# A change to a kernel

A Trainium2 kernel in raw Bass. Each change is traced through the code before it is run; then its result is given, and at the end why.

## The inputs

From the reference program:

~~~python
D_MODEL = 2048
BATCH = 1
SEQ = 256
DEPTH = 1
HEAD_DIM = 128
N_ATTN_HEADS = 8
ATTN_W = N_ATTN_HEADS * HEAD_DIM
DILATED_PATTERNS = ((128, 1), (512, 4), (2048, 16))
BAND_BLOCK = 128
N_GLA_HEADS = 4
GLA_DK = 128
GLA_DV = 256
GLA_KW = N_GLA_HEADS * GLA_DK
GLA_VW = N_GLA_HEADS * GLA_DV
GLA_GATE_RANK = 16
GLA_TAU = 16.0
GLA_CHUNK = 64
MIX_COLS = 3 * ATTN_W + 2 * GLA_KW + 2 * GLA_VW + GLA_GATE_RANK
N_MEM = 256
N_XATTN_HEADS = 4
XATTN_W = N_XATTN_HEADS * HEAD_DIM
D_FF = 5632
ROPE_THETA = 10000.0
EPS = 1e-6
NEG = -1e30
DEPTH_2 = 2
N_REC = (DEPTH_2 + 1) // 2
N_ATT = DEPTH_2 // 2
RG_WIDTH = 2048
RG_HEADS = 8
RG_BLOCK = RG_WIDTH // RG_HEADS
CONV_WIDTH = 4
RG_C = 8.0
HG_HEADS = 16
HG_DK = 128
HG_DV = 128
HG_QK = HG_HEADS * HG_DK
HG_WIDTH = HG_HEADS * HG_DV
HG_CHUNK = 64
REC_IN = 2 * RG_WIDTH + 2 * HG_QK + 2 * HG_WIDTH
REC_OUT = RG_WIDTH + HG_WIDTH
ATT_HEADS = 8
ATT_DH = 128
ATT_QK = ATT_HEADS * 2 * ATT_DH
ATT_WIDTH = ATT_HEADS * 2 * ATT_DH
def setup_inputs(seed=0):
    out = dict(first_inputs(seed))
    for name, value in second_inputs(seed + 1).items():
        if name != "x":
            out[name + "_2"] = value
    return out
def setup_inputs(seed=0):
    import zlib
    import numpy as np
    out = dict(_drawn_inputs(seed))
    spreads = {}
    factors = {'ffn1_norm': 4.544,
     'mix_norm': 2.842,
     'attn_q_norm': 8.0,
     'attn_k_norm': 8.0,
     'gla_b_gate2': 8.0,
     'gla_out_norm': 6.604,
     'xattn_norm': 8.0,
     'mem_norm': 8.0,
     'xattn_q_norm': 8.0,
     'xattn_k_norm': 8.0,
     'ffn2_norm': 6.631,
     'rec_norm_2': 8.0,
     'rg_conv_b_2': 3.827,
     'rg_b_gate_a_2': 8.0,
     'rg_b_gate_x_2': 8.0,
     'hg_out_norm_2': 8.0,
     'att_norm_2': 8.0,
     'att_q_norm_2': 8.0,
     'att_k_norm_2': 8.0,
     'att_sub_norm_2': 8.0}
    for name, (base, spread) in spreads.items():
        noise = np.random.default_rng([zlib.crc32(name.encode()), seed]).standard_normal(out[name].shape)
        drawn = base * np.exp(spread * noise) if base else spread * noise
        out[name] = __import__('jax').numpy.asarray(drawn.astype(out[name].dtype))
    for name, factor in factors.items():
        out[name] = (out[name] * factor).astype(out[name].dtype)
    return out
~~~

## The kernel

This version passes the check below. Parts that the changes do not touch are left out, as marked.

~~~python
from contextlib import ExitStack
import concourse.bass as bass
import numpy as np
from concourse import mybir
F32 = mybir.dt.float32
F32R = mybir.dt.float32r
I32 = mybir.dt.int32
ACT = mybir.ActivationFunctionType
ALU = mybir.AluOpType
AX = mybir.AxisListType
P = 128
S = 256
NB = S // P
D = 2048
KD = D // P
# ... lines 16 to 18 left out
RING = 4
UT = 8
# ... lines 21 to 25 left out
COLS = {}
# ... lines 27 to 63 left out
def block_kernel(nc, w, t_in, out):
    ctx = ExitStack()
    with ctx:
# ... lines 67 to 70 left out
        raw = [sb(f"w_raw{s}", [P, UT * P]) for s in range(RING)]
        wh = [sb(f"w_high{s}", [P, UT * P], F32R) for s in range(RING)]
        wl = [sb(f"w_low{s}", [P, UT * P], F32R) for s in range(RING)]
        X = sb("residual", [P, KD, S])
        XN = sb("normed", [P, KD, 2 * S], F32R)
        Y = sb("mixed", [P, KD, 2 * S], F32R)
        part_ = sb("parts", [P, 2, S])
# ... lines 78 to 102 left out
        R = sb("rstd_spread", [P, S])
# ... lines 104 to 108 left out
        gw = sb("gate_weights", [P, UT * P])
# ... lines 110 to 117 left out
        wgr_h, wgr_l = (Y[:, KD - 1, n * S:(n + 1) * S].rearrange("p (k c) -> p k c", k=KD) for n in range(2))
# ... lines 119 to 137 left out
        bank = [ctx.enter_context(nc.psum_tensor(f"bank{b}", [P, 512], F32)) for b in range(8)]
        gemm = bank[0:2]
        p_sum, p_bc, p_a, p_b, p_t, p_o = bank[2:]
        four = [*gemm, p_a, p_b]
        rec_banks = (p_bc, p_o)
        token_banks = [(gemm[0], gemm[1]), (p_b, p_o)]
        scores, mixes = (*gemm, p_bc, p_o), (p_bc, p_o, p_t, p_sum)
# ... lines 145 to 157 left out
        part_ready, evacuated = sem("part_ready"), sem("evacuated")
# ... lines 159 to 195 left out
            place[name] = (q, g, units, groups)
            q, g = q + units // RING, g + groups
        names = list(place)
        down = [n for n in names if n.startswith("dn")]
        halves = {f"{n}{half}": (n, half - 1) for n in ("wout", "rouA", "rouB", "aout") for half in (1, 2)}
        adds = [n for n in names if n in down or n in halves or n == "xo"]
        def added(name):
            return KD * (adds.index(name) + 1)
        def tiles(name):
            return PARTS["abc".index(name[3])] // 2 if name in down else UT
        def hidden(name):
            return sum(PARTS) * (name[2] == "2") + sum(PARTS[:"abc".index(name[3])])
        def after(name):
            k = names.index(name) + 1
            return tiles(names[k]) if k < len(names) else None
        NORMED = {"up1a": 0, "mixa": 1, "memk": 2, "xq": 3, "up2a": 4, "rg": 5, "att": 6}
        GAINS = ["ffn1_norm", "mix_norm", "mem_norm", "xattn_norm", "ffn2_norm", "rec_norm_2", "att_norm_2"]
        CHUNKED = {"up1a": 0, "memk": 1}
        SQUARED = {"mixa": 0, "xq": 1, "up2a": 2, "rg": 3, "att": 4}
        TOKENS = ("mixa", "att", "memk", "xq")
        SPREADS = {"up1a": 0, "mixa": 1, "up2a": 2, "rg": 3}
        PREPARES = {names[names.index(n) - 1]: n for n in ("mixa", "up2a", "rg", "att")}
        SQUARES = PREPARES | {"wout2": "xq"}
        takes, at = {}, 0
        for n in names:
            takes[n] = place[n][1] - at
            if n not in adds:
                at += place[n][3]
        AT_A = {0: [(("values", 0), 1), (("score", 1), 1)], 2: [(("mix", 0), 1)], 3: [(("store", 0), 1), (("weigh", 1), 1)],
                6: [(("turn", 1), 1)], 8: [(("mix", 1), 1), (("rope0", 0), 0), (("sum0", 0), 0)], 9: [(("store", 1), 1), (("rope1", 0), 0)],
                10: [(("sum1", 0), 0)], 11: [(("scale", 0), 0)], 13: [(("face", 0), 0)], 14: [(("score", 0), 0)],
                16: [(("rope0", 1), 0), (("sum0", 1), 0)], 17: [(("rope1", 1), 0)], 18: [(("weigh", 0), 0)], 19: [(("sum1", 1), 0)],
                20: [(("turn", 0), 0)], 21: [(("scale", 1), 0)], 23: [(("face", 1), 0)]}
        AT_D = {0: [("values", 1), ("weigh", 1)], 3: [("turn", 1)], 5: [("mix", 1)], 6: [("norm", 1)],
                8: [("gate", 1), ("rope0", 0), ("sum0", 0), ("rope1", 0)], 9: [("sum1", 0)], 10: [("oturn", 1)], 11: [("scale", 0), ("store", 1)],
                12: [("face", 0)], 14: [("score", 0)]}
        AT_G = {0: [("values", 1), (4, 1)], 1: [(5, 1)], 2: [(6, 1)], 3: [(7, 1)], 4: [(8, 1)], 6: [("mix", 1)],
                7: [("norm", 1), ("prepare", 0)], 8: [("gate", 1)], 9: [(0, 0), (1, 0)], 10: [("oturn", 1), (2, 0)],
                11: [("store", 1), (3, 0)]}
        AT_H = {0: [("values", 1), (7, 1)], 1: [(8, 1)], 3: [("mix", 1)], 4: [("norm", 1)], 5: [("gate", 1)], 7: [("oturn", 1)],
                8: [("prepare", 0)], 9: [("store", 1)], 10: [(0, 0), (1, 0)]}
        AT_H |= {j: [(j - 9, 0)] for j in range(11, 16)}
        AT_R = {0: [("gates", 1)], 1: [("powers", 1)], 3: [("root", 1)], 4: [("conv", 0)], 5: [("scan", 1)]}
        def left(table, n, slots):
            steps = {}
            for e in range(max(back for at_slot in table.values() for _, back in at_slot)):
                for j in range(slots):
                    steps[e * slots + j] = [(step, n + e - back) for step, back in table.get(j, [])
                                            if 0 <= n + e - back < n]
            return steps
        GATES = {1: [("gains", 0)], 5: [("table", 0)], 9: [("rank", 0)], 11: [("gate", 0)], 13: [("log", 0)]}
        TABLE = {1: [("gains", 0)], 5: [("table", 0)]}
        PAIRS = HEADS_A // 2
        CARRIED = left(AT_A, 2, 24)
# ... lines 250 to 255 stand in the diff
        def k_of(t, wide):
            return 2 + t if wide else 2 * t + 1
        def by_kind(x, wide):
            return x.rearrange("p (k t) d -> p k t d", k=2) if wide else x.rearrange("p (t k) d -> p t k d", k=2)
        def for_both(x, wide):
            return x.unsqueeze(2).broadcast_to([P, 2, 2, x.shape[2]]) if wide else \
                x.unsqueeze(1).broadcast_to([P, 2, 2, x.shape[2]])
        FEATURES = {"gla": 4, "hg": 8, "rg": 8}
        def rec_end(it, heads):
            if heads == 1:
                return it * 12 + (place["gla"][0] * RING + 12)
            return (it - HEADS_G) * 16 + (place["hg"][0] * RING + 16)
        def head_columns(heads):
            return [(b, n, slice(n * S // heads, (n + 1) * S // heads)) for b in range(NB) for n in range(heads)]
        def qk_banks(it, wide):
            return token_banks[1] if wide else token_banks[(it // 2 + it % 2) % 2]
        def v_banks(it, wide):
            return token_banks[0] if wide else token_banks[it // 2]
        def qk_end(it, wide):
            if wide:
                return (it - PAIRS) * 16 + (place["att"][0] * RING + 8)
            return place["mixa"][0] * RING + it // 2 * 24 + it % 2 * 8 + 8
        def v_end(it, wide):
            if wide:
                return (it - PAIRS) * 16 + (place["att"][0] * RING + 16)
            return place["mixa"][0] * RING + it // 2 * 24 + 24
        def schedule(table, n, j, head, run):
            for step, back in table.get(j, []):
                h = head - back
                if isinstance(h, int) and not 0 <= h < n:
                    continue
                run(step, h)
        block = ctx.enter_context(nc.Block())
        @block.sync
        def _(sp):
            def load(qq, slot, src, width, free=True):
                if free:
                    sp.wait_ge(wl_done, qq * RING + (slot - RING + 1))
                sp.dma_start(raw[slot][:, 0:width], src).then_inc(w_in[slot], 16)
            def load_tokens(qq, slot, src, k0):
                sp.wait_ge(wl_done, qq * RING + (slot - RING + 1))
                sp.dma_start(raw[slot][:, :].rearrange("p (n c) -> p n c", n=4),
                             src[:, :, k0 * P:(k0 + 2) * P].rearrange("n p c -> p n c")).then_inc(w_in[slot], 16)
            def load_heads(qq, dst, src, slot, done=w_in):
                sp.wait_ge(wl_done, qq * RING + (slot - RING + 1))
                sp.dma_start(dst.rearrange("p (n c) -> p n c", c=2 * P), src.rearrange("n p c -> p n c")).then_inc(done[slot], 16)
            def load_mixer():
                src = w["mixa"].rearrange("(h t f) p c -> h t f p c", t=3, f=2)
                for u in range(48):
                    sb_, g, m = u // 24, u // 8 % 3, u % 8
                    k0 = m % 4 * 2 * P
                    qq, slot = place["mixa"][0] + u // RING, u % RING
                    if g == 2:
                        load_heads(qq, raw[slot][:, :], src[4 * sb_:4 * sb_ + 4, 2, m // 4, :, k0:k0 + 2 * P], slot)
                        continue
                    for n, done in enumerate((w_in, w_more)):
                        load_heads(qq, raw[slot][:, n * 4 * P:(n + 1) * 4 * P],
                                   src[4 * sb_ + 2 * g + n, 0:2, m // 4, :, k0:k0 + 2 * P], slot, done)
# ... lines 314 to 321 left out
            def load_gla():
                src = w["gla"].rearrange("(i t f) p c -> i t f p c", t=6, f=2)
                for i in range(HEADS_G):
                    for u in range(12):
                        qq = i * 3 + place["gla"][0] + u // RING
                        if u < FEATURES["gla"]:
                            load(qq, u % RING, src[i, u // 2, u % 2], UT * P)
# ... lines 329 to 331 left out
            def load_hg():
                src = w["hg"].rearrange("(i t f) p c -> i t f p c", t=8, f=2)
                with sp.Fori(0, HEADS_H // 2) as i:
                    for u in range(16):
                        qq, slot = i * 4 + (place["hg"][0] + u // RING), u % RING
                        if u < FEATURES["hg"]:
                            load(qq, slot, src[i, 2 + u // 2, u % 2], UT * P)
# ... lines 339 to 341 left out
                        sp.wait_ge(wl_done, qq * RING + (slot - RING + 1))
                        for n, done in ((1, w_more), (0, w_in)):
                            sp.dma_start(raw[slot][:, n * 4 * P:(n + 1) * 4 * P].rearrange("p (n c) -> p n c", c=2 * P),
                                         src[i, 6 * n:6 * n + 2, m // 4, :, k0:k0 + 2 * P].rearrange("n p c -> p n c")
                                         ).then_inc(done[slot], 16)
# ... lines 347 to 358 left out
                    row = 8 if name == "memv" else 0
                    for j in range(units):
                        load_tokens(q0 + j // RING, j % RING, src[row + j // RING:row + 8:2], 2 * (j % RING))
                    continue
                if name == "mixa":
                    load_mixer()
                    continue
                if name == "att":
                    load_last()
                    continue
                if name == "gla":
                    load_gla()
                    continue
                if name == "hg":
                    load_hg()
                    continue
                if q0 == 0:
                    load_x(0)
                    sp.dma_start(vec[:, :], t_in["vec"]).then_inc(vec_in, 16)
                    load(0, 0, src[0], width, free=False)
                    load_x(1)
                    load(0, 1, src[2], width, free=False)
                    load_x(2)
                    load_x(3)
                    load(0, 2, src[1], width, free=False)
                    load(0, 3, src[3], width, free=False)
                    for s in range(RING):
                        load(1, s, src[RING + s], width)
                    sp.dma_start(con[:, :], t_in["con"]).then_inc(con_in, 16)
                    first = 2
                elif name == "dn1a":
                    sp.dma_start(level_mask[:, :, :], t_in["masks"]).then_inc(loaded, 16)
                    sp.dma_start(wglr[:, :, :], t_in["wglr"]).then_inc(loaded, 16)
                    sp.dma_start(wg2[:, :], t_in["wg2"]).then_inc(loaded, 16)
                elif name in NORMED:
                    for s in range(RING):
                        load(q0, s, src[OPENING[s]], width)
                    first = 1
                if name in halves:
                    def load_half(i):
                        for s in range(RING):
                            load(i + q0, s, src[i * 2 * RING + (4 * (s // 2) + 2 * halves[name][1] + s % 2)], width)
                    if name == "wout2":
                        load_half(0)
                        load_mem()
                        first = 1
                    with sp.Fori(first, units // RING) as i:
                        load_half(i)
                    continue
                with sp.Fori(first, units // RING) as i:
                    for s in range(RING):
                        load(i + q0, s, src[i * RING + s], width)
            for n in range(4):
                sp.wait_ge(x_done, KD * (len(adds) - 1) + 4 * (n + 1))
                sp.dma_start(out[:, 4 * n:4 * n + 4, :], X[:, 4 * n:4 * n + 4, :]).then_inc(stored, 16)
# ... lines 414 to 425 stand in the diff
                        hi, lo = wh[slot][:, t * P:(t + 1) * P], wl[slot][:, t * P:(t + 1) * P]
                        x = src[:, k0 + k, :]
                        stop = stops and k == nk - 1
                        if t % 2:
                            nc.tensor.matmul(banks[b][:, 0:S], lo, x[:, 0:S], start=False, stop=False)
                        last = nc.tensor.matmul(banks[b][:, :], hi, x, start=starts and k == 0, stop=stop)
                        if t % 2 == 0:
                            last = nc.tensor.matmul(banks[b][:, 0:S], lo, x[:, 0:S], start=False, stop=False)
                        t += 1
                last.then_inc(pe_unit, 1)
            def unit_whole(qq, slot, n, src, base):
                pe.wait_ge(wl_done, qq * RING + (slot + 1))
                for t in range(UT):
                    b, k = four[(n + t // 4) % 4], t % 4
                    if n + t // 4 == 0:
                        pe.wait_ge(crs["stored"], k + 1)
                    if k == 0 and n + t // 4 >= 4:
                        pe.wait_ge(x_done, base + n + t // 4 - 3)
                    hi, lo = wh[slot][:, t * P:(t + 1) * P], wl[slot][:, t * P:(t + 1) * P]
                    nc.tensor.matmul(b[:, 0:S], hi, src[:, k, 0:S], start=k == 0, stop=False)
                    nc.tensor.matmul(b[:, 0:S], hi, src[:, k, S:2 * S], start=False, stop=False)
                    last = nc.tensor.matmul(b[:, 0:S], lo, src[:, k, 0:S], start=False, stop=k == 3)
                last.then_inc(pe_unit, 1)
            def unit2(qq, j, grp, src, opens=False, later=None):
                b, half = (j % 2, j // 2) if opens and j < RING else (j // 2 % 2, j % 2)
                unit(qq + j // RING, j % RING,
                     [(b, UT * half, UT, half == 0, half == 1, grp + (b if opens and j < RING else j // 2))], src,
                     later=later)
            def unit_tokens(qq, slot, k0, src, banks, starts, stops):
                pe.wait_ge(wl_done, qq * RING + (slot + 1))
                high = wh[slot][:, :].rearrange("p (n k c) -> p n k c", n=4, k=2)
                low = wl[slot][:, :].rearrange("p (n k c) -> p n k c", n=4, k=2)
                for k in range(UT // 4):
                    hi, lo = high[:, :, k, :], low[:, :, k, :]
                    for b in range(NB):
                        x_hi = src[:, k0 + k, b * P:(b + 1) * P]
                        x_lo = src[:, k0 + k, S + b * P:S + (b + 1) * P]
                        nc.tensor.matmul(banks[b][:, :], x_hi, hi, start=starts and k == 0, stop=False)
                        nc.tensor.matmul(banks[b][:, :], x_hi, lo, start=False, stop=False)
                        last = nc.tensor.matmul(banks[b][:, :], x_lo, hi, start=False, stop=stops and k == UT // 4 - 1)
                last.then_inc(pe_unit, 1)
            def bodies(name, nb, body, peel=1):
                q0, g0, units, groups = place[name]
                n, qb, gb = units // nb, nb // RING, groups * nb // units
                peel = min(peel, n)
                for i in range(peel):
                    body(i, i * qb + q0, i * gb + g0)
                if peel < n:
                    with pe.Fori(peel, n) as i:
                        body(i, i * qb + q0, i * gb + g0)
            def sum_chunks(name):
                pe.wait_ge(pre["used"], 4 * (CHUNKED[name] + 1))
                for b in range(NB):
                    for t in range(2):
                        last = nc.tensor.matmul(p_sum[:, b:b + 1], chunk_sums[name][:, t, b * P:(b + 1) * P],
# ... lines 481 to 509 left out
            def attention(step, it, wide):
# ... lines 511 to 544 left out
                if step == "turn":
# ... lines 546 to 548 left out
                    for c in range(3 if wide else 6):
                        last = nc.tensor.transpose((p_t, p_sum)[c // 3][:, c % 3 * P:(c % 3 + 1) * P],
                                                   Bf[:, c * P:(c + 1) * P], C_("ident"))
                    last.then_inc(att["transposed"], 1)
                if step == "mix":
# ... lines 554 to 559 left out
                    else:
                        pe.wait_ge(att["valued"], it // 2 + 1)
                        for n in range(2):
                            c0 = (it % 2 * 2 + n) * P
                            nc.tensor.matmul(p_t[:, n * S:(n + 1) * S], V_A[:, 0, c0:c0 + P], PT_A[n][:, 0:2, :],
                                             start=True, stop=False)
                            last = nc.tensor.matmul(p_t[:, n * S + P:(n + 1) * S], V_A[:, 1, c0:c0 + P], PT_A[n][:, 2, :],
                                                    start=False, stop=True)
                    last.then_inc(att["mixed"], 1)
                if step == "oturn":
                    pe.wait_ge(out_["gated"], it - PAIRS + 1)
                    for n in range(2):
                        for b in range(NB):
                            last = nc.tensor.transpose(p_t[:, (2 * n + b) * P:(2 * n + b + 1) * P],
                                                       O[:, b, n * P:(n + 1) * P], C_("ident"))
                    last.then_inc(out_["turned"], 1)
            def gates(step):
# ... lines 577 to 585 left out
                if step == "gate":
                    pe.wait_ge(gla["rank"], 1)
                    for hd in range(HEADS_G):
                        last = nc.tensor.matmul((p_t, p_sum)[hd // 2][:, (hd % 2) * S:(hd % 2 + 1) * S],
                                                wg2[:, hd * P:(hd + 1) * P], glr[:, 0:S], start=True, stop=True)
                    last.then_inc(gla["gate_sum"], 1)
            def decay(step, it, heads):
# ... lines 593 to 601 left out
                elif step == "oturn":
                    pe.wait_ge(rec["gated"], it + 1)
                    for n in range(2):
                        for b in range(NB):
                            last = nc.tensor.transpose(p_t[:, (2 * n + b) * P:(2 * n + b + 1) * P],
# ... lines 607 to 618 left out
                        if step == 8:
                            last = nc.tensor.matmul(b_out[:, hd * P:(hd + 1) * P], B[:, 2 + hd, 0:P], C[:, hd, P:S],
                                                    start=True, stop=True)
                            continue
                        rhs = B if step == 0 else C
                        for b in range(NB):
                            c = 2 * hd + b
                            if step == LEVELS - 1:
                                k_even, q_odd = B[:, 2 + hd, b * P:b * P + P // 2], C[:, hd, b * P + P // 2:(b + 1) * P]
                                last = nc.tensor.matmul(b_out[0:P // 2, c * P // 2:(c + 1) * P // 2], k_even, q_odd,
                                                        start=True, stop=True)
                                continue
                            last = nc.tensor.matmul(b_out[:, c * P:(c + 1) * P], B[:, 2 + hd, b * P:(b + 1) * P],
                                                    rhs[:, hd, b * P:(b + 1) * P], start=True, stop=True)
                    last.then_inc(dec["round"], 1)
            def recur(step, it):
                if step == "gates":
                    pe.wait_ge(lru["conv"], it + 1)
                    pe.wait_ge(lru["w_in"], it * 16 + 16)
                    for gate, b_out in enumerate((p_a, p_b)):
                        for n in range(2):
                            for k in range(2):
                                t = (gate * 2 + n) * 2 + k
                                last = nc.tensor.matmul(b_out[:, n * S:(n + 1) * S], gw[:, t * P:(t + 1) * P],
                                                        C[:, k, :], start=k == 0, stop=k == 1)
                    last.then_inc(lru["gated"], 1)
            def heads_phase(name, nb, table, run, opening={}, opener=None, then=None, it0=0):
                n = place[name][2] // nb
                def body(i, qq, grp):
                    first = isinstance(i, int) and i == 0
                    for j in range(nb):
                        if first:
                            for step, h in opening.get(j, []):
                                (opener or run)(step, h)
                        schedule(table, n, j, i, run)
                        if first:
                            normed(name, j)
                        if j < FEATURES[name]:
                            unit2(qq, j, grp, XN, first and name in NORMED)
                            continue
                        m = j - FEATURES[name]
                        if m == 0 and first and name == "gla":
                            pe.wait_ge(att["maxed"], PAIRS)
                        wait = (att["valued"], 2) if first and name == "gla" else (rec["valued"], i + it0)
                        token_unit(name, qq, j, m, rec_banks, wait if m == 0 else None)
                bodies(name, nb, body)
                if then:
                    first_pass(then, left(table, n, nb), run)
            def first_pass(name, steps, run):
                q0, g0, units, _ = place[name]
                for j in range(units):
                    for step, h in steps.get(j, []):
                        run(step, h)
                    if j == 0:
# ... lines 673 to 679 stand in the diff
                unit_tokens(qq + u // RING, u % RING, 2 * m, XN, banks, m == 0, m == 7)
            def mixer():
                q0, g0, _, _ = place["mixa"]
                freed = {2: (att["freed"], 1), 3: (att["freed"], 2), 4: (att["valued"], 1), 5: (att["freed"], 3)}
                pe.wait_ge(evacuated, g0)
                for u in range(48):
                    n, j = u // 24, u % 24
                    if n == 0:
                        for step, h in GATES.get(j, []):
                            attention(step, h, False)
                    schedule(AT_A, 2, j, n, lambda s_, h: attention(*pair(s_, h), False))
                    if n == 0:
                        normed("mixa", j)
                    token_unit("mixa", q0, u, u % 8, token_banks[u // 8 % 2], freed.get(u // 8) if u % 8 == 0 else None)
            def last_heads():
                def run(step, h):
                    attention(step, h + PAIRS, True)
                def body(i, qq, grp):
                    first = isinstance(i, int) and i == 0
                    for j in range(16):
                        if first:
                            for step, h in TABLE.get(j, []):
                                attention(step, h, True)
                        schedule(AT_D, HEADS_D, j, i, run)
                        if first:
                            normed("att", j)
                        wait = None
                        if j == 0 and not first:
                            wait = (att["freed"], i + PAIRS)
                        if j == 8:
                            wait = (evacuated, grp) if first else (att["valued"], i + 2)
                        token_unit("att", qq, j, j % 8, token_banks[j < 8], wait)
                bodies("att", 16, body)
                first_pass("aout1", left(AT_D, HEADS_D, 16), run)
            def project(name):
                def body(i, qq, grp):
                    opens = isinstance(i, int) and i == 0 and name in NORMED
                    for j in range(RING):
                        if opens:
                            normed(name, j)
                        later = None
                        if name == "up1a" and isinstance(i, int) and i == 0 and j in (0, 2):
                            later = (rms["low"], 4 * (j + 2))
                        if name == "up1a" and isinstance(i, int) and i == 2:
                            if j == 0:
                                sum_chunks("up1a")
                            if j == 1:
                                spread(rms, 0, S)
                        unit2(qq, j, grp, XN, opens, later)
                bodies(name, RING, body, peel=3 if name == "up1a" else 1)
            def add_phase(name, ready):
                half = tiles(name)
                def body(i, qq, grp):
                    for j in range(RING):
                        if isinstance(i, int) and i == 0 and j % 2 == 0:
                            pe.wait_ge(*ready[j // 2])
                        unit(qq, j, [(j % 2, half * (j // 2), half, j < 2, j >= 2, grp + j % 2)], Y)
                bodies(name, RING, body)
            def second_pass(name):
                def body(i, qq, grp):
                    for j in range(RING):
# ... lines 741 to 744 left out
                        unit(qq, j, [(j % 2, UT, UT, True, True, grp + j)], Y)
                bodies(name, RING, body, peel=KD // RING if name == "wout2" else 1)
            def cross():
# ... lines 748 to 757 left out
                def turn(hd):
# ... lines 759 to 761 left out
                    for kb in range(NB):
                        for b in range(NB):
                            c = 2 * kb + b
                            last = nc.tensor.transpose((p_t, p_sum)[hd % 2][:, c * P:(c + 1) * P],
                                                       probs[hd][:, b, kb * P:(kb + 1) * P], C_("ident"))
                    last.then_inc(crs["transposed"], 1)
                def turn_rows(rows, banks, done):
                    for hd in range(HEADS_X):
                        for b in range(NB):
                            last = nc.tensor.transpose(banks[hd // 2][:, hd % 2 * S + b * P:hd % 2 * S + (b + 1) * P],
# ... lines 772 to 774 left out
                q0, g0, _, _ = place["memk"]
# ... lines 776 to 781 left out
                q0, g0, _, _ = place["xq"]
                for j in range(8):
                    normed("xq", j)
                    if j == 0:
                        pe.wait_ge(evacuated, g0)
                    if j == 5:
                        pe.wait_ge(mem["scaled"], 2)
                        turn_rows(key_rows, (p_bc, p_o), mem["turned"])
                    unit_tokens(q0 + j // RING, j % RING, 2 * j, Y, gemm, j == 0, j == 7)
                q0, g0, _, _ = place["memv"]
                for j in range(8):
                    if j == 1:
# ... lines 794 to 796 left out
                        turn_rows(query_rows, (p_t, p_sum), crs["turned"])
# ... lines 798 to 812 left out
            STARTS = {"wout1": (att["stored"], PAIRS), "wout2": (tail["stored"], HEADS_G),
                      "rouA1": (lru["stored"], HEADS_R // 2), "rouA2": (lru["stored"], HEADS_R),
# ... lines 815 to 819 left out
            for name in names:
# ... lines 821 to 836 left out
                if name == "xo":
                    q0, g0, _, _ = place[name]
                    for j in range(8):
                        unit_whole(q0 + j // RING, j % RING, 2 * j, Y, added(name) - KD)
                    pe.wait_ge(x_done, added(name) - 2)
                if name == "rg":
                    heads_phase("rg", 8, AT_R, recur, then="rouA1")
                if name == "hg":
                    heads_phase("hg", 16, AT_H, lambda s, i: decay(s, i + HEADS_G, 2), then="rouB1", it0=HEADS_G)
                if name == "att":
                    pe.wait_ge(lam_s["products"], 1)
                    nc.tensor.matmul(p_t[:, 0:2], ones[:, :], lam[:, 0:2], start=True, stop=True).then_inc(lam_s["sums"], 1)
                    last_heads()
        @block.scalar
        def _(act):
            own = Order(act, act_order)
            A_ = nc.scalar.activation
            def split(qq, slot, width):
                act.wait_ge(w_in[slot], qq * 16 + 16)
                if isinstance(qq, int) and place["mixa"][0] <= qq < place["gla"][0] and (qq - place["mixa"][0]) // 2 % 3 < 2:
                    n = qq - place["mixa"][0]
                    act.wait_ge(w_more[slot], 16 * (n // 6 * 4 + n % 6 + 1))
                if not (isinstance(qq, int) and qq == 0):
                    act.wait_ge(pe_unit, qq * RING + (slot - RING + 1))
                A_(wh[slot][:, 0:width], raw[slot][:, 0:width], ACT.Copy).then_inc(wh_done, 1)
# ... lines 862 to 870 left out
            def part_out(qq, j, grp, b, scale=1.0, banks=gemm, parts=part):
                act.wait_ge(pe_unit, (qq + j // RING) * RING + (j % RING + 1))
                if not (isinstance(grp, int) and grp < len(banks)):
                    act.wait_ge(evacuated, grp - (len(banks) - 1))
                if scale == 1.0:
                    A_(parts[b], banks[b][:, S:2 * S], ACT.Copy).then_inc(part_ready, 1)
                else:
                    nc.scalar.mul(parts[b], banks[b][:, S:2 * S], scale).then_inc(part_ready, 1)
            def bodies(name, nb, body, per=0, first=1):
                q0, g0, units, groups = place[name]
                n, qb, gb = units // nb, nb // RING, groups * nb // units
                peel = n if after(name) == tiles(name) else n - 1
                for i in range(first):
                    body(i, q0 + i * qb, g0 + i * gb, peel == i)
                repeat(act, [own], first, peel, per, lambda i: body(i, i * qb + q0, i * gb + g0, False))
                if peel < n and n > 1:
                    body(n - 1, (n - 1) * qb + q0, (n - 1) * gb + g0, True)
# ... lines 888 to 895 left out
            def high(name, n, src):
                if not isinstance(n, int):
                    act.sem_inc(act_passed, 1)
                to, g0 = Y if name == "xq" else XN, COLS[GAINS[NORMED[name]]][0]
                gain = vec[:, g0 + n:g0 + n + 1] if isinstance(n, int) else vec[:, bass.ds(n + g0, 1)]
# ... lines 901 to 912 left out
            def attention(step, it, wide):
# ... lines 914 to 952 left out
                if step == "turn":
# ... lines 954 to 956 left out
                    A_(PT_A[0], p_t[:, 0:3 * P], ACT.Copy).then_inc(att["copied"], 1)
# ... lines 958 to 972 left out
                if step == "store" and wide:
                    act.wait_ge(out_["turned"], it - PAIRS + 1)
                    act.sem_inc(act_passed, 1)
                    for n in range(2):
                        y = 2 * (it - PAIRS) + n
                        hi = Y[:, y, 0:S] if isinstance(y, int) else Y[:, bass.ds(y, 1), 0:S].rearrange("p a s -> p (a s)")
                        last = A_(hi, p_t[:, n * S:(n + 1) * S], ACT.Copy, scale=V_("att_sub_norm_2", n))
                    last.then_inc(out_["high"], 1)
            def decay(step, it, heads, y0, grp):
# ... lines 982 to 997 left out
                if step == "store":
                    act.wait_ge(rec["turned"], it + 1)
                    act.sem_inc(act_passed, 1)
                    x = p_t.rearrange("p (n s) -> p n s", n=2)
                    if heads == 2:
                        last = A_(Y[:, bass.ds(y0, 2), 0:S], x, ACT.Copy, scale=V_("hg_out_norm_2"))
                    else:
                        for n in range(2):
                            last = A_(Y[:, bass.ds(y0 + n, 1), 0:S], x[:, n:n + 1, :], ACT.Copy, scale=V_("gla_out_norm", n))
# ... lines 1007 to 1089 left out
            def first_pass(name, steps, run):
                q0, g0, units, _ = place[name]
                for j in range(units):
# ... lines 1093 to 1095 left out
                    part_out(q0, j, g0 + j, j % 2, banks=lead(name, j))
            def second_pass(name):
# ... lines 1098 to 1105 left out
                if name == "wout2":
                    q0, g0, units, _ = place[name]
                    for i in range(units // RING):
                        body(i, q0 + i, g0 + RING * i, i == units // RING - 1)
# ... lines 1110 to 1118 left out
            def cross():
# ... lines 1120 to 1126 left out
                def copy_probs(hd):
                    act.wait_ge(crs["transposed"], hd + 1)
                    A_(PX[hd], (p_t, p_sum)[hd % 2][:, :], ACT.Copy).then_inc(crs["copied"], 1)
                q0, g0, _, _ = place["memk"]
# ... lines 1131 to 1136 left out
                q0, g0, _, _ = place["xq"]
                for j in range(8):
# ... lines 1139 to 1143 left out
                    if j == 5:
                        for r in range(2):
                            act.wait_ge(mem["turned"], r + 1)
                            A_(KX[:, 2 * r:2 * r + 2, :], (p_bc, p_o)[r][:, :], ACT.Copy).then_inc(mem["keyed"], 1)
                q0, g0, _, _ = place["memv"]
                for j in range(8):
                    ahead("memv", q0, j, 8, True)
                    if j == 0:
                        act.wait_ge(pe_unit, q0 * RING)
                        A_(query_rows[:, 0, :], gemm[0][:, :], ACT.Copy).then_inc(crs["kept"], 1)
                        for b in range(NB):
                            if b:
                                act.wait_ge(crs["also_kept"], 1)
                            A_(sq[:, 2 * b:2 * b + 2, :], gemm[b][:, :], ACT.Square).then_inc(crs["squared"], 1)
                    if j == 1:
                        for r in range(2):
                            act.wait_ge(crs["turned"], r + 1)
                            A_(Dm[:, 2 * r:2 * r + 2, :], (p_t, p_sum)[r][:, :], ACT.Copy,
# ... lines 1162 to 1172 left out
                for hd in range(HEADS_X):
                    act.wait_ge(crs["mixed"], hd + 1)
                    A_(Y[:, hd, 0:S], mixes[hd][:, 0:S], ACT.Copy).then_inc(crs["high"], 1)
            def x_tile(n):
                return X[:, n, :] if isinstance(n, int) else X[:, bass.ds(n, 1), :].rearrange("p a s -> p (a s)")
            def heads_phase(name, nb, table, run, per=0, opening={}, opener=None):
                q0, g0, units, groups = place[name]
# ... lines 1180 to 1196 left out
                first_pass(names[names.index(name) + 1], left(table, n, nb),
                           lambda s_, h: run(s_, h, g0 + groups - takes[name]))
# ... lines 1199 to 1224 left out
            for n in range(4):
# ... lines 1226 to 1228 left out
                if n < 3:
                    split(0, n, UT * P)
            for name in names:
                q0, g0, units, groups = place[name]
# ... lines 1233 to 1265 left out
                if name == "att":
                    act.wait_ge(lam_s["sums"], 1)
                    A_(lam[:, 2:4], p_t[:, 0:2], ACT.Exp).then_inc(lam_s["powers"], 1)
                    last_heads()
        @block.vector
        def _(dve):
            own = Order(dve, dve_order)
            TT, TS, STT = nc.vector.tensor_tensor, nc.vector.tensor_scalar, nc.vector.scalar_tensor_tensor
            def split(qq, slot, width):
                dve.wait_ge(wh_done, qq * RING + (slot + 1))
                TT(wl[slot][:, 0:width], raw[slot][:, 0:width], wh[slot][:, 0:width].bitcast(F32),
# ... lines 1277 to 1283 left out
            def bodies(name, nb, body, per=0, first=1):
                q0, g0, units, groups = place[name]
                n, qb, gb = units // nb, nb // RING, groups * nb // units
                peel = n if after(name) == tiles(name) else n - 1
                for i in range(first):
                    body(i, q0 + i * qb, g0 + i * gb, peel == i)
                repeat(dve, [own], first, peel, per, lambda i: body(i, i * qb + q0, i * gb + g0, False))
                if peel < n and n > 1:
                    body(n - 1, (n - 1) * qb + q0, (n - 1) * gb + g0, True)
            def take(name, grp, b, dst, by=R):
                dve.wait_ge(part_ready, grp + 1)
                TT(inc[:, b, :], gemm[b][:, 0:S], part[b], ALU.add).then_inc(evacuated, 1)
                dve.wait_ge(evacuated, grp + 1)
# ... lines 1297 to 1299 left out
            def add_to_x(name, grp, b, n, scale, banks=gemm):
                dve.wait_ge(part_ready, grp + 1)
                STT(out=inc[:, b, :], in0=banks[b][:, 0:S], scalar=scale, in1=part[b], op0=ALU.mult,
                    op1=ALU.add).then_inc(evacuated, 1)
                dve.wait_ge(evacuated, grp + 1)
                TT(x_tile(n), x_tile(n), inc[:, b, :], ALU.add).then_inc(x_done, 1)
            def low(name, n, src):
                to, g0 = Y if name == "xq" else XN, COLS[GAINS[NORMED[name]]][0]
# ... lines 1308 to 1310 left out
                gain = vec[:, g0 + n:g0 + n + 1] if isinstance(n, int) else vec[:, bass.ds(n + g0, 1)]
# ... lines 1312 to 1333 left out
            def first_pass(name, steps, run):
                q0, g0, units, _ = place[name]
                for j in range(units):
# ... lines 1337 to 1339 left out
                    add_to_x(name, g0 + j, j % 2, j, 1.0, lead(name, j))
            def second_pass(name):
# ... lines 1342 to 1350 left out
                if name == "wout2":
                    q0, g0, units, _ = place[name]
                    for i in range(units // RING):
                        body(i, q0 + i, g0 + RING * i, i == units // RING - 1)
# ... lines 1355 to 1373 left out
            def both(a, b, y0, done):
                hi = Y[:, bass.ds(y0, 2), 0:S]
# ... lines 1376 to 1378 left out
                TT(Y[:, bass.ds(y0, 2), S:2 * S], prod[:, :, :], hi.bitcast(F32), ALU.subtract).then_inc(done, 1)
            def copy_both(src, y, done):
                hi = Y[:, y, 0:S] if isinstance(y, int) else Y[:, bass.ds(y, 1), 0:S].rearrange("p a s -> p (a s)")
                lo = Y[:, y, S:2 * S] if isinstance(y, int) else Y[:, bass.ds(y, 1), S:2 * S].rearrange("p a s -> p (a s)")
# ... lines 1383 to 1385 left out
            def attention(step, it, wide):
# ... lines 1387 to 1391 left out
                if step == "gate" and not wide:
                    dve.wait_ge(gla["gate_sum"], 1)
                    for hd in range(HEADS_G):
                        own.did(TS(FD[:, hd, :], (p_t, p_sum)[hd // 2][:, (hd % 2) * S:(hd % 2 + 1) * S],
# ... lines 1396 to 1482 left out
                if step == "store" and not wide:
                    x = p_t.rearrange("p (n s) -> p n s", n=2)
                    dve.wait_ge(att["mixed"], it + 1)
                    own.did(TS(Y[:, 2 * it:2 * it + 2, 0:S], x, 1.0, None, ALU.mult))
                    own.settle()
                    TT(Y[:, 2 * it:2 * it + 2, S:2 * S], x, Y[:, 2 * it:2 * it + 2, 0:S].bitcast(F32),
# ... lines 1489 to 1500 left out
                if step == "store" and wide:
                    dve.wait_ge(out_["high"], it - PAIRS + 1)
                    dve.sem_inc(dve_passed, 1)
                    for n in range(2):
                        y = 2 * (it - PAIRS) + n
                        row = Y[:, y, :] if isinstance(y, int) else Y[:, bass.ds(y, 1), :].rearrange("p a s -> p (a s)")
                        last = STT(out=row[:, S:2 * S], in0=p_t[:, n * S:(n + 1) * S], scalar=V_("att_sub_norm_2", n),
                                   in1=row[:, 0:S].bitcast(F32), op0=ALU.mult, op1=ALU.subtract)
                    last.then_inc(tail["stored"], 1)
            def decay(step, it, heads, y0, gain):
# ... lines 1511 to 1540 left out
                if step == "store":
                    dve.wait_ge(rec["high"], it + 1)
                    dve.sem_inc(dve_passed, 1)
                    x = p_t.rearrange("p (n s) -> p n s", n=2)
                    for n0, n1 in ((0, 2),) if heads == 2 else ((0, 1), (1, 2)):
                        rows = bass.ds(y0 + n0, n1 - n0)
                        last = STT(out=Y[:, rows, S:2 * S], in0=x[:, n0:n1, :], scalar=V_(gain, n0),
                                   in1=Y[:, rows, 0:S].bitcast(F32), op0=ALU.mult, op1=ALU.subtract)
# ... lines 1549 to 1636 left out
            def cross():
# ... lines 1638 to 1693 left out
                for j in range(8):
                    ahead("memv", q0, j, 8, True)
                    if j == 0:
                        dve.wait_ge(pe_unit, q0 * RING)
                        nc.vector.tensor_copy(query_rows[:, 1, :], gemm[1][:, :]).then_inc(crs["also_kept"], 1)
# ... lines 1699 to 1710 left out
                for hd in range(HEADS_X):
                    dve.wait_ge(crs["high"], hd + 1)
                    TT(Y[:, hd, S:2 * S], mixes[hd][:, 0:S], Y[:, hd, 0:S].bitcast(F32),
# ... lines 1714 to 1716 left out
            for n in range(4):
                for t in range(4 * n, 4 * n + 4):
                    low("up1a", t, X[:, t, :])
                if n < 3:
                    split(0, n, UT * P)
            for name in names:
                q0, g0, units, groups = place[name]
                if name.startswith("up"):
                    h0 = hidden(name)
                    def hidden_tile(i, at_):
                        row = Y[:, i, :] if isinstance(i, int) else Y[:, bass.ds(i, 1), :].rearrange("p a s -> p (a s)")
# ... lines 1728 to 1731 left out
                    def late(j):
# ... lines 1733 to 1735 left out
                        if j == 1:
                            dve.wait_ge(rms["kept"], SPREADS[name] + 1)
                            dve.wait_ge(evacuated, 4)
# ... lines 1739 to 1746 left out
                    def body(i, qq, grp, last):
                        opens = isinstance(i, int) and i == 0 and name in NORMED
                        held = name == "up1a" and isinstance(i, int) and i < 2
                        for j in range(RING):
                            ahead(name, qq, j, RING, last)
                            if held:
                                if j >= 2 if i == 0 else j % 2:
                                    k = 2 * i + (j - 2 if i == 0 else j // 2)
                                    dve.wait_ge(part_ready, k + 1)
                                    TT(C[:, k, :], gemm[k % 2][:, 0:S], part[k % 2], ALU.add).then_inc(evacuated, 1)
# ... lines 1757 to 2002 left out
def kernel(**inputs):
# ... lines 2004 to 2017 left out
    w = {"mem": np.concatenate([tiled(a["xattn_w_k"][0], UT), tiled(a["xattn_w_v"][0], UT)])}
    for f in (1, 2):
        gate, up, dn = a[f"ffn{f}_w_gate"][0], a[f"ffn{f}_w_up"][0], a[f"ffn{f}_w_down"][0]
        for c, n in enumerate(PARTS):
            tag, c0 = "abc"[c], sum(PARTS[:c]) * P
            pair = [tiled(m[:, c0:c0 + n * P], UT).reshape(n, 1, 2, P, UT * P) for m in (gate, up)]
            w[f"up{f}{tag}"] = np.concatenate(pair, axis=1).reshape(-1, P, UT * P)
            w[f"dn{f}{tag}"] = paired(tiled(dn[c0:c0 + n * P], n // 2))
    w["mixa"] = tiled(columns(w_in, [(part * 1024 + h * P, P) for h in range(HEADS_A) for part in range(3)]), UT)
    w["gla"] = tiled(columns(w_in, [c for h in range(HEADS_G) for c in
                                    ((3072 + P * h, P), (3584 + P * h, P), (4096 + 256 * h, 256), (5120 + 256 * h, 256))]), UT)
    w["wout"] = paired(tiled(a["w_out"][0], UT))
    w["xq"] = tiled(a["xattn_w_q"][0], UT)
    xo = tiled(a["xattn_w_o"][0], 4).reshape(8, 2, P, 4 * P)
    w["xo"] = np.ascontiguousarray(xo.transpose(0, 2, 1, 3)).reshape(8, P, UT * P)
    rec = a["rec_w_in_2"][0]
    w["rg"] = tiled(columns(rec, [(part * 2048 + 256 * h, 256) for h in range(HEADS_R) for part in range(2)]), UT)
    gates = np.stack([a["rg_w_gate_a_2"][0], a["rg_w_gate_x_2"][0]], axis=1)
    gates = gates.reshape(HEADS_R, 2, 2, P, 2, P).transpose(0, 3, 1, 4, 2, 5)
    w["gates"] = np.ascontiguousarray(gates).reshape(HEADS_R, P, UT * P)
    w["rouA"], w["rouB"] = (paired(tiled(m, UT)) for m in np.split(a["rec_w_out_2"][0], 2))
    w["hg"] = tiled(columns(rec, [(c0 + 256 * h, 256) for h in range(HEADS_H // 2) for c0 in (8192, 4096, 6144, 10240)]), UT)
    w["att"] = tiled(columns(a["att_w_in_2"][0], [(part * 2048 + 256 * h, 256) for h in range(HEADS_D) for part in range(4)]), UT)
    w["aout"] = paired(tiled(a["att_w_out_2"][0], UT))
# ... lines 2042 to 2049 left out
~~~

## The check

Each version is built for the chip and then run in the instruction-level simulator with its race detector on. The run must end, and the outputs must be finite and agree with the reference within bounds. A version can fail by a data race, a semaphore race, a deadlock, NaN or inf, wrong values, a read of memory that it has not written, or a refusal by the build. The simulator fills memory that was never written with NaN and refuses most reads of bytes that still belong to an earlier tile. The race detector takes semaphore waits and drains, with what follows from them, as order. Queue order serves between TensorE's matmuls and transposes, except in the row-tile case below; on another engine it does not order a compute instruction's write after an earlier compute instruction's read, whatever the distance. It also counts as data races, when nothing orders them, two engines on one PSUM bank and 32-partition quadrant, reads included; two matmuls from different row tiles of one tiling mode into one bank and quadrant; and two Pool instructions in which different Q7 cores both read or both write the same 16 partitions, the cores being counted from each operand's start partition. A wait on an engine's compute instruction covers its earlier compute instructions. Most reads of SBUF or PSUM bytes last written under another tensor's name are refused, padding included.

## Change 1, to the kernel above

~~~diff
--- before.py
+++ after.py
@@ -250,6 +250,8 @@
         def pair(step, n):
             return step[0], 2 * n + step[1]
         def lead(name, j):
+            if name == "rouA1" and j // 2 % 2:
+                return p_t, p_o
             return (p_b, p_o) if name == "aout1" and j < 2 else gemm
         def q_of(t, wide):
             return t if wide else 2 * t
@@ -414,12 +416,12 @@
             sp.wait_ge(stored, 16 * 4)
         @block.tensor
         def _(pe):
-            def unit(qq, slot, parts, src, banks=gemm, later=None):
+            def unit(qq, slot, parts, src, banks=gemm, later=None, depth=2):
                 pe.wait_ge(wl_done, qq * RING + (slot + 1))
                 t = 0
                 for b, k0, nk, starts, stops, grp in parts:
-                    if starts and not (isinstance(grp, int) and grp < len(banks)):
-                        pe.wait_ge(evacuated, grp - (len(banks) - 1))
+                    if starts and not (isinstance(grp, int) and grp < depth):
+                        pe.wait_ge(evacuated, grp - (depth - 1))
                     for k in range(nk):
                         if later and k == nk // 2:
                             pe.wait_ge(*later)
@@ -673,7 +675,8 @@
                         pe.wait_ge(*STARTS[name])
                     if name == "aout1" and j == 2:
                         pe.wait_ge(att["valued"], 2 + HEADS_D)
-                    unit(q0 + j // RING, j % RING, [(j % 2, 0, UT, True, True, g0 + j)], Y, banks=lead(name, j))
+                    unit(q0 + j // RING, j % RING, [(j % 2, 0, UT, True, True, g0 + j)], Y, banks=lead(name, j),
+                         depth=4 if name == "rouA1" and j >= 2 else 2)
             def token_unit(name, qq, u, m, banks, wait):
                 if wait:
                     pe.wait_ge(*wait)
~~~

### Trace

1. The diff, in order.
- `lead`: for `rouA1`, units with `j // 2 % 2` equal to 1 return `(p_t, p_o)`; all other cases keep their banks. By `p_sum, p_bc, p_a, p_b, p_t, p_o = bank[2:]`, these are bank 6 and bank 7.
- `unit`: new parameter `depth=2` replaces `len(banks)` in the `evacuated` wait.
- PE `first_pass`: passes `depth=4` for `rouA1` with j >= 2, else 2.

2. Other callers of `unit`. `unit2`, `add_phase` and `second_pass` give no banks, so `len(gemm)` was 2 and depth is 2. `first_pass` always gave a pair. `unit_whole`, which walks `four`, is a separate function with its own `x_done` wait. No printed call changes its threshold except the intended one.

3. Bank sequence for the 16 units of `rouA1`, with b = j % 2: j=0,1 use gemm 0,1; j=2,3 use p_t,p_o; j=4,5 gemm; j=6,7 p_t,p_o; and so on to j=12,13 gemm; j=14,15 p_t,p_o. Each bank returns after exactly four groups.

4. Does the PE wait cover each reuse? Group g is out when `evacuated` reaches g+1.
- j=0: waits g0-1, so group g0-2 is out of gemm[0]. j=1: waits g0, covering g0-1 in gemm[1].
- j=4: waits g0+4-3 = g0+1, so group g0 is out of gemm[0].
- j=6: waits g0+3, so group g0+2 is out of p_t. j=7: g0+4, for p_o.
- j=15: waits g0+12, so group g0+11 is out of p_o.
All are exact, and none is short by one.

5. Do both readers finish before `evacuated` rises? ACT copies `banks[b][:, S:2 * S]` and increments `part_ready`; DVE waits `part_ready` at grp+1, reads `banks[b][:, 0:S]` and only then increments `evacuated`. Thus ACT's read is covered transitively. The two engines' reads of one bank are ordered by the same wait, so no bank collision arises.

6. Do readers select the same bank? ACT has `part_out(q0, j, g0 + j, j % 2, banks=lead(name, j))`, DVE has `add_to_x(..., lead(name, j))`. Both use the altered `lead`, which is defined outside the engine blocks. The operand shapes stay [128, 256] fp32 within a 2 KiB bank, which ACT and DVE may read.

7. SBUF staging: `parts[b]` still has two slots. `part_out` keeps `len(banks)` = 2 and waits `evacuated` at grp-1, so group grp-2's part has been consumed. `inc[:, b, :]` and its consumer stay on DVE with the same waits. The deeper PE run does not loosen either.

8. First new access: j=2 into p_t, waiting only g0-1. Who used p_t and p_o last? The cross-attention `mixes` include both; ACT copies them, DVE subtracts after `crs["high"]`, and PE later passes `crs["stored"]` at k+1 for k up to 3 in `unit_whole`. The `up2`/`dn2` phases and `rg` follow. `rg` has `FEATURES` 8 with eight units per head, so no token unit touches `rec_banks`.

9. Does a carried `rg` step collide? `left(AT_R, ...)` places `gates` of head 7 at j=0. Its matmuls write `p_a` and `p_b`, banks 4 and 5. The other recur steps on PE show no p_t or p_o. The printed `spread` and `normed` bodies are left out, but `normed` is called within `rg` before this phase and `rouA1` is absent from `PREPARES` and `SQUARES`, so no norm work runs beside it by the printed tables.

10. Following phase: `rouA2` runs in gemm with depth 2. Its first group g0+16 waits g0+15, far past gemm[0]'s last group g0+12; its second waits g0+16, so p_t and p_o (groups g0+14, g0+15) are out too. The later `hg` token units on p_o and `oturn` on p_t come after this on PE. They therefore inherit the order.

11. Accumulation bits: each `rouA1` group opens with `start=True` at k=0 and uses the full 512 columns. The Trainium skill's PSUM page says that clears the bank's written bits over the quadrants; no second group is open in p_t or p_o, so sums are not lost.

12. Could PE deadlock or meet an ambiguous count? Thresholds only fall from grp-1 to grp-3, so a wait satisfiable before remains so. `evacuated` in this phase is incremented by DVE in sequence, each followed by DVE's own wait at grp+1. `pe_unit` rises in the same order, one per unit, so ACT's waits retain their meaning.

13. Weighing: the riskiest access is j=2's write to p_t under a looser wait, closed by the `crs["stored"]` waits long before and by the absence of p_t users in `rg`. Reuse four groups later matches depth 4 exactly. The left-out norm lines are the remaining doubt; the forecast is a pass.

Verdict before the run: it passes the check (chance of passing: 88 in 100).

### Result

The version passed the check. It also gave the right result on a Trainium2 chip.

## Why change 1 passed

A near version failed with a data race:

~~~text
PsumBankConflict: PSUM bank conflict (core 0): PE WRITE(bank0) and the earlier Activation READ(bank0) both use PSUM bank 0, partitions 0-31, and nothing orders them: the earlier instruction is Activation instruction #1588 and engine PE is only synchronized with Activation instructions through #1587.
Prior Instruction I-11967 : ACT Activation wait:S[evacuated]>=R[Activation_tmp_11964] out=[dt.float32@parts_set:[[512, 128], [1, 256]]] in=[dt.float32@bank0_set+256:[[512, 128], [1, 256]], 0, 1, 0] func=ActivationFunctionType.Copy  update:S[part_ready]++1
[cut]
~~~

From that version to this one:

~~~diff
--- before.py
+++ after.py
@@ -677,5 +677,5 @@
                         pe.wait_ge(att["valued"], 2 + HEADS_D)
                     unit(q0 + j // RING, j % RING, [(j % 2, 0, UT, True, True, g0 + j)], Y, banks=lead(name, j),
-                         depth=4 if name == "rouA1" else 2)
+                         depth=4 if name == "rouA1" and j >= 2 else 2)
             def token_unit(name, qq, u, m, banks, wait):
                 if wait:
~~~

The weak place is the entry to `rouA1`. Inside the phase, with the new `lead`, each bank comes back after four groups, so `depth=4` fits: j=4 waits `evacuated` at g0+1, which covers group g0 in `gemm[0]`. The first two units, however, follow `rg`, whose groups alternate between the two `gemm` banks. At j=0 the last user of `gemm[0]` is group g0-2, so `evacuated` must reach g0-1; at j=1 it must reach g0. The condition `and j >= 2` keeps depth 2 there and gives exactly these values.

The near version gave depth 4 to every unit, so j=0 waited only for g0-3, which covers groups through g0-4. Its message names a PE write of bank 0 and the ACT copy from columns 256 on of `bank0`, with PE ordered only through the preceding ACT instruction, #1587. Since only j=0 and j=1 differ, and bank 0 is `gemm[0]`, the write is likely the j=0 one and the read likely that of group g0-2.

At j=2 the wait is g0-1, but `p_t` has no printed user in `rg`. The need to order PE and ACT on a bank comes from the message and the Trainium skill's PSUM page; the counts come from the code.

The trace in hindsight. Step 4 decided it: it recounts j=0 as g0-1 for group g0-2 and j=1 as g0 for group g0-1, the very guard that the near version lacked. Step 13 ranked j=2's write to `p_t` as riskiest, while the near run shows the race at entry on bank 0. Step 9 rested partly on left-out `spread` and `normed` bodies and on the unprinted order of names, and steps 8 and 10 also rest on that order. The simulator pass settles that the detector saw no conflict on `p_t` or `p_o` in this version; the right result on the chip was reported separately.

To carry over. When a phase rotates over more PSUM banks and its wait is loosened to match, count the first use of each bank against the previous phase's rotation, since the deeper distance holds only once the new rotation is in force.
